# A change to a kernel

A Trainium2 kernel in raw Bass for eight cores. Each change is traced through the code before it is run; then its result is given, and at the end why.

## The inputs

From the reference program:

~~~python
D_MODEL = 1024
BATCH = 4
SEQ = 8192
DEPTH = 4
N_MIXERS = 2
EPS = 1e-6
CHUNK = 128
A_WIDTH = 2 * D_MODEL
A_GROUPS = 8
A_GROUP_DIM = A_WIDTH // A_GROUPS
B_WINDOWS = (2, 4, 8, 16)
B_GROUPS = len(B_WINDOWS)
B_WIDTH = D_MODEL
B_GROUP_DIM = B_WIDTH // B_GROUPS
D_FF = ((8 * D_MODEL + 3 * 256 - 1) // (3 * 256)) * 256
N_A_LAYERS = (DEPTH + 1) // 2
N_B_LAYERS = DEPTH // 2
kernel_name = 'hybrid_gmlp_pool_swiglu_trunk'
def setup_inputs(seed: int = 0) -> dict:
    key = jax.random.key(seed)
    ks = jax.random.split(key, 20)
    f32 = jnp.float32
    d = D_MODEL
    x = jax.random.normal(ks[0], (BATCH, SEQ, d), f32)
    a_w_in = jax.random.normal(ks[1], (N_A_LAYERS, d, 2 * A_WIDTH), f32) * d ** -0.5
    a_ln_g = 1.0 + 0.02 * jax.random.normal(ks[2], (N_A_LAYERS, A_WIDTH), f32)
    a_ln_b = 0.02 * jax.random.normal(ks[3], (N_A_LAYERS, A_WIDTH), f32)
    a_w_s = jnp.tril(jax.random.normal(ks[4], (N_A_LAYERS, A_GROUPS, CHUNK, CHUNK), f32) * CHUNK ** -0.5)
    a_b_s = 1.0 + 0.1 * jax.random.normal(ks[5], (N_A_LAYERS, A_GROUPS, CHUNK), f32)
    a_w_out = jax.random.normal(ks[6], (N_A_LAYERS, A_WIDTH, d), f32) * A_WIDTH ** -0.5
    b_w_in = jax.random.normal(ks[7], (N_B_LAYERS, d, B_WIDTH), f32) * d ** -0.5
    b_w_grp = jax.random.normal(ks[8], (N_B_LAYERS, B_GROUPS, B_GROUP_DIM, B_GROUP_DIM), f32) * B_GROUP_DIM ** -0.5
    b_scale = 1.0 + 0.1 * jax.random.normal(ks[9], (N_B_LAYERS, B_WIDTH), f32)
    b_w_out = jax.random.normal(ks[10], (N_B_LAYERS, B_WIDTH, d), f32) * B_WIDTH ** -0.5
    mix_pre_g = 1.0 + 0.02 * jax.random.normal(ks[11], (DEPTH, d), f32)
    mix_post_g = 1.0 + 0.02 * jax.random.normal(ks[12], (DEPTH, d), f32)
    ffn_pre_g = 1.0 + 0.02 * jax.random.normal(ks[13], (DEPTH, d), f32)
    ffn_post_g = 1.0 + 0.02 * jax.random.normal(ks[14], (DEPTH, d), f32)
    ffn_w_gate = jax.random.normal(ks[15], (DEPTH, d, D_FF), f32) * d ** -0.5
    ffn_w_up = jax.random.normal(ks[16], (DEPTH, d, D_FF), f32) * d ** -0.5
    ffn_w_down = jax.random.normal(ks[17], (DEPTH, D_FF, d), f32) * D_FF ** -0.5
    return {'x': x, 'a_w_in': a_w_in, 'a_ln_g': a_ln_g, 'a_ln_b': a_ln_b,
            'a_w_s': a_w_s, 'a_b_s': a_b_s, 'a_w_out': a_w_out,
            'b_w_in': b_w_in, 'b_w_grp': b_w_grp, 'b_scale': b_scale, 'b_w_out': b_w_out,
            'mix_pre_g': mix_pre_g, 'mix_post_g': mix_post_g,
            'ffn_pre_g': ffn_pre_g, 'ffn_post_g': ffn_post_g,
            'ffn_w_gate': ffn_w_gate, 'ffn_w_up': ffn_w_up, 'ffn_w_down': ffn_w_down}
~~~

## The kernel

This version passes the check below. Parts that the changes do not touch are left out, as marked.

~~~python
import numpy as np
import concourse.bass as bass
import concourse.mybir as mybir
from concourse.bass_utils import run_bass_kernel_spmd
F32 = mybir.dt.float32
BF16 = mybir.dt.bfloat16
I32 = mybir.dt.int32
AF = mybir.ActivationFunctionType
ALU = mybir.AluOpType
AX = mybir.AxisListType
NCORES = 8
# ... lines 12 to 19 stand in the diff
EPS = 1e-6
MAGIC = float(0x5F3759DF)
GC_LNG, GC_LNB, GC_BSC, GC_N = 0, 32, 64, 80
BASE = 16512
PIECE = 8192
W_BYTES = 135168
DN_OFF = NJP * PIECE
class Op:
    __slots__ = ("eng", "fn", "deps", "sig", "sigidx", "dsem", "dval", "pos", "gidx", "clk", "ckey")
    def __init__(self, eng, fn, dsem=None, dval=0):
        self.eng = eng
        self.fn = fn
        self.deps = []
        self.sig = False
        self.sigidx = 0
        self.dsem = dsem
        self.dval = dval
class Sched:
    ENGS = ("pe", "act", "dve", "pool", "sp")
    def __init__(self):
        self.ops = {e: [] for e in self.ENGS}
        self.res = {}
        self.dma_count = {}
        self.eclk = {e: {} for e in self.ENGS}
        self.gcount = 0
    def add(self, eng, fn, reads=(), writes=(), dsem=None, after=()):
        if dsem is not None:
            self.dma_count[dsem] = self.dma_count.get(dsem, 0) + 16
            op = Op(eng, fn, dsem, self.dma_count[dsem])
            op.ckey = ("dma", id(dsem))
# ... lines 50 to 57 left out
        res = self.res
# ... lines 59 to 88 left out
        rkey = op.ckey if op.dsem is None else (op.ckey, op.pos)
# ... lines 90 to 99 left out
    def emit(self, nc, engsem):
# ... lines 101 to 133 left out
        with nc.Block() as block:
# ... lines 135 to 147 left out
            def _(e):
                run("sp", e)
                for sem, cnt in self.dma_count.items():
                    e.wait_ge(sem, cnt)
def split_chunks(n):
    sizes = {0: [4] * (n // 4), 1: [4] * (n // 4 - 2) + [3] * 3, 2: [4] * (n // 4 - 1) + [3] * 2,
             3: [4] * (n // 4) + [3]}[n % 4]
    out = []
    c = 0
    for s in sizes:
        out.append(list(range(c, c + s)))
# ... lines 159 to 175 stand in the diff
    w_dn = dram("w_dn", [4, 128, NJ * D])
    w_av = dram("w_av", [2, 4, 128, 4096])
    w_au = dram("w_au", [2, 4, 128, 4096])
    w_ao = dram("w_ao", [2, 128, 16 * D])
    w_bi = dram("w_bi", [2, 128, KC * D])
    w_bo = dram("w_bo", [2, 128, KC * D])
    w_bg = dram("w_bg", [2, 128, 4 * 2 * 256])
    gains = dram("gains", [16, D])
    gvec_d = dram("gvec", [128, GC_N])
    wsT_d = dram("a_w_sT", [2, 128, 1024])
# ... lines 186 to 192 stand in the diff
            self.esz = 2 if dt == BF16 else 4
            self.off = off
            self.cols = cols
            self.t = nc.alloc_sbuf_tensor_at(name, [128, cols], dt, offset=BASE + off)
        def v(self, c0=0, n=None):
# ... lines 198 to 203 stand in the diff
            lo = self.off + c0 * self.esz
            hi = lo + n * self.esz
            return tuple(range(lo // KG, (hi + KG - 1) // KG))
    o = W_BYTES
    NXR, NHB, NST = 4, 2, 8
    XR = [Buf("XR%d" % i, o + i * 4096, 1024, F32) for i in range(NXR)]
    o += NXR * 4096
    HB = [Buf("HB%d" % i, o + i * 2048, 1024, BF16) for i in range(NHB)]
    o += NHB * 2048
    TMP = Buf("TMP", o, 1024, F32)
    MSA = [Buf("MSA%d" % i, o + i * 2048, 512, F32) for i in range(2)]
    o += 4096
    GPRE = Buf("GPRE", o, 1024, F32)
    o += 4096
    GPOST = Buf("GPOST", o, 1024, F32)
# ... lines 219 to 221 left out
    GREG = o
    G = Buf("G", GREG, NJ * T, BF16)
    SG = Buf("SG", GREG + 24576, 512, F32)
    XP = [Buf("XP%d" % i, GREG + i * 4096, 1024, F32) for i in range(2)]
    U = Buf("U", GREG + 8192, 16 * T, BF16)
    MSA.append(Buf("MSA2", GREG + 24576, 512, F32))
    NP = 3
    PL = [Buf("PL%d" % i, GREG + 12288 + i * 2048, 1024, BF16) for i in range(NP)]
    P = [Buf("P%d" % i, GREG + 12288 + (NP + i) * 2048, 1024, BF16) for i in range(NP)]
# ... lines 231 to 236 left out
    GV = Buf("GV", o, GC_N, F32)
# ... lines 238 to 240 left out
    ST = [Buf("ST%d" % i, o + i * 64, 16, F32) for i in range(NST)]
    o += NST * 64
    assert BASE + o <= 229344, o
    GU = [Buf("GU%d" % i, i * PIECE, 4096, BF16) for i in range(NJP)]
    DN = Buf("DN", DN_OFF, NJ * D, BF16)
    WV = [Buf("WV%d" % i, 16384 + i * PIECE, 4096, BF16) for i in range(4)]
    WU = [Buf("WU%d" % i, 49152 + i * PIECE, 4096, BF16) for i in range(4)]
    WO = Buf("WO", 81920, 16 * D, BF16)
    BIAS = Buf("BIAS", 0, 2048, F32)
    BSB = Buf("BSB", 4096, 1024, F32)
    WSM = Buf("WSM", 8192, 1024, BF16)
    WSA = [Buf("WSA%d" % i, b, 1024, F32) for i, b in enumerate((GREG + 16384, 10240))]
    GP0 = Buf("GP0", 10240, 1024, F32)
    MASK = Buf("MASK", 14336, 128, F32)
    V = [Buf("V%d" % i, 114688 + i * 4096, 2048, BF16) for i in range(4)]
    JV = Buf("JV", 131072, 2048, BF16)
    JK = Buf("JK", 131072, 1024, BF16)
    IDF = Buf("IDF", 131072, 128, F32)
# ... lines 259 to 265 stand in the diff
    engsem = {e: nc.alloc_semaphore("sem_" + e) for e in ("pe", "act", "dve", "pool")}
    sems = {}
    def sem(name):
        if name not in sems:
            sems[name] = nc.alloc_semaphore("s_" + name)
        return sems[name]
    def dma(q, name, out, in_, reads, writes, after=()):
        return S.add(q, lambda e: e.dma_start(out=out, in_=in_), reads, writes, dsem=sem(name), after=after)
    def mm(out, lhsT, rhs, start, stop, reads, writes):
        return S.add("pe", lambda e: e.matmul(out, lhsT=lhsT, rhs=rhs, start=start, stop=stop), reads, writes)
    def act(out, in_, func, reads, writes, scale=None, accum=None):
        kw = {}
        if scale is not None:
            kw["scale"] = scale
        if accum is not None:
            kw["accum_out"] = accum
        return S.add("act", lambda e: e.activation(out=out, in_=in_, func=func, **kw), reads, writes)
    def dve(fn, reads, writes):
        return S.add("dve", fn, reads, writes)
    def kb(b, n=1):
        return tuple(("ps", b + i) for i in range(n))
    def bank(b, n=512):
        return ps[:, b * 512:b * 512 + n]
    rot = {"b": 0, "st": 0, "hb": 0, "nhb": NHB}
# ... lines 290 to 293 left out
    def pair():
        if rot["b"] % 2:
            rot["b"] = (rot["b"] + 1) % 8
        b = rot["b"]
        rot["b"] = (b + 2) % 8
        return b
    def stat():
        rot["st"] = (rot["st"] + 1) % NST
        return rot["st"]
    def hbuf():
        rot["hb"] = (rot["hb"] + 1) % rot["nhb"]
        return rot["hb"]
# ... lines 306 to 321 stand in the diff
    def load_gain(buf, name, r, after=()):
        dma("sp", name, buf.v(), gains[r].partition_broadcast(128), (), buf.k(), after)
    last = {"pe": None, "t": 0, "tr": None, "wl": None}
    cnt = {"xp": len(first.chunks), "xr": 0, "pre": 0, "post": 0}
    def xp_load(after=()):
        q = cnt["xp"]
        if q >= len(pre_list):
            return
        cnt["xp"] = q + 1
        b = XP[q % 2]
        dma("sp", "xp%d" % (q % 2), b.v(), x_in[pre_list[q][1]], (), b.k(), after)
    def xr_load(after=()):
        q = cnt["xr"]
        if q >= len(post_list):
            return None
        cnt["xr"] = q + 1
        t, c = post_list[q]
# ... lines 339 to 345 stand in the diff
        dve(lambda e: e.tensor_scalar(out=x, in0=b.v(0, w), scalar1=EPS * 256.0, scalar2=None, op0=ALU.add), ks, ks)
        dve(lambda e: e.tensor_scalar(out=y.bitcast(I32), in0=x.bitcast(I32), scalar1=-0.5, scalar2=MAGIC,
                                      op0=ALU.mult, op1=ALU.add), ks, ks)
        for a in (3.0, 12.0):
            if w == 1:
                dve(lambda e: e.scalar_tensor_tensor(out=c, in0=y, scalar=y, in1=x, op0=ALU.mult, op1=ALU.mult),
                    ks, ks)
            else:
                dve(lambda e: e.tensor_tensor(out=c, in0=y, in1=y, op=ALU.mult), ks, ks)
# ... lines 355 to 369 stand in the diff
        t, c = pre_list[q]
        xb = XR[q] if t is first else XP[q % 2]
        hb = HB[hbuf()]
        s = stat()
        op = square(xb.v(), xb.k(), hb if t is first else JK, s, 0)
        rstd(s, 1)
        normed(xb, GP0, hb, s, 0)
        if t.idx > 1:
            o_, keys = hcols(t, t.chunks.index(c))
            S.add("sp", lambda e: e.dma_start_transpose(out=o_, in_=hb.v()), hb.k(), keys,
                  dsem=sem("tr%d_%d" % (t.idx % 2, t.chunks.index(c))))
        if t is not first:
            xp_load()
        return op, hb
    def tr0(t, ci, hb):
        o_, keys = hcols(t, ci)
        b = single()
        pb = bank(b).bitcast(BF16)
        for k in range(KC):
            p_, i_ = pb[:, k * 128:(k + 1) * 128], hb.v(k * 128, 128)
            S.add("pe", lambda e, p_=p_, i_=i_: e.transpose(p_, i_, IDN.v()), hb.k(k * 128, 128) + IDN.k(), kb(b))
        return act(o_, pb.rearrange("p (k t) -> p k t", k=KC), AF.Copy, kb(b), keys)
    hq = []
    def hload(i):
        if i - 1 < len(tiles):
            hall(tiles[i - 1])
        if i < len(tiles) and tiles[i].pidx > 0:
            for ci in range(len(tiles[i].chunks)):
# ... lines 398 to 405 stand in the diff
    def hstep():
        if hq:
            hone()
        if hq and hq[0][0].idx <= last["t"] + 1:
            hone()
    def hall(t):
        while hq and hq[0][0] is t:
            hone()
    pending = []
# ... lines 415 to 423 stand in the diff
    def flush():
        if not pending:
            return
        q, t, c = pending[0]
        s, i = stat(), hbuf()
        if t.pidx < npass - 1:
            square(XR[q % NXR].v(), XR[q % NXR].k(), JK if t.kind == "A" and not t.last else HBX[i], s, 0)
            rstd(s, 1)
        finish(s, 0, HBX[i], i)
    def post(b):
        q = cnt["post"]
# ... lines 435 to 456 stand in the diff
            load_gain(GPOST, "gpost", gain_row(t.pidx + 1, True))
        pending.append((q, t, c))
        if t.kind != "B" and not (t.kind == "A" and t.last):
            hstep()
    deferred = []
    todo = []
    def wload(name, buf, c0, n, ap, after=()):
        after = list(after) + ([last["tr"]] if last["tr"] is not None else [])
        last["wl"] = dma("pool", name, buf.v(c0, n), ap, (), buf.k(c0, n), after)
        return last["wl"]
    def ld_gu(l, jp, after=()):
        return wload("gu%d" % jp, GU[jp], 0, 4096, w_gu[l, jp], after)
    def ld_dn(l, q, after=()):
        n = min(4096, NJ * D - q * 4096)
        wload("dn%d" % q, DN, q * 4096, n, w_dn[l][:, q * 4096:q * 4096 + n], after)
    def ld_v(j, q, after=()):
        return wload("av%d" % q, WV[q], 0, 4096, w_av[j, q], after)
    def ld_u(j, q, after=()):
        return wload("au%d" % q, WU[q], 0, 4096, w_au[j, q], after)
    def ld_o(j, q, after=()):
        wload("ao%d" % q, WO, q * 4096, 4096, w_ao[j][:, q * 4096:(q + 1) * 4096], after)
    def ld_bi(j, q):
        wload("bi%d" % q, WBI, q * 4096, 4096, w_bi[j][:, q * 4096:(q + 1) * 4096])
    def ld_bo(j, q):
        wload("bo%d" % q, WBO, q * 4096, 4096, w_bo[j][:, q * 4096:(q + 1) * 4096])
    def ld_b(j, jp):
        if jp == 0:
            dma("sp", "wgf", WGF.v(), w_bg[j], (), WGF.k())
# ... lines 485 to 491 stand in the diff
        dma("sp", "ws", WSA[j].v(), wsT_d[j], (), WSA[j].k())
        dma("sp", "mask", MASK.v(), maskT_d, (), MASK.k())
    def ld_bs(j):
# ... lines 495 to 505 stand in the diff
            deferred.pop(0)()
    def run_todo(op):
        if todo:
            todo.pop(0)([op])
    def tile_f(t):
        last["t"] = t.idx
        rot["nhb"] = NHB
        l, n, h = t.layer, t.n, t.h
        np_ = next_pass(t) if t.last else None
        order = list(range(NJ))
        if t.i == 0 and passes[t.pidx - 1][0] == "A":
            order = list(range(4, 8)) + list(range(0, 4)) + list(range(8, NJ))
        hall(t)
        for jn, j in enumerate(order):
            jp, jj = divmod(j, 2)
            b = pair()
# ... lines 522 to 533 stand in the diff
                        ld_ws(np_[1] // 2)
                        ld_bs(np_[1] // 2)
                    elif 2 <= jp < 6:
                        ld_v(np_[1] // 2, jp - 2)
                else:
                    ld_b(np_[1] // 2, jp)
            if jn == 2 and not deferred:
                flush()
            if jn % 2 == 1:
                run_todo(pe)
                run_deferred()
        hload(t.idx + 2)
# ... lines 546 to 553 stand in the diff
            post(b)
    def setup_ws(j):
        dve(lambda e: e.tensor_tensor(
            out=WSM.v().rearrange("p (g t) -> p g t", g=8), in0=WSA[j].v().rearrange("p (g t) -> p g t", g=8),
            in1=MASK.v().unsqueeze(1).broadcast_to([128, 8, 128]), op=ALU.mult), WSA[j].k() + MASK.k(), WSM.k())
    def setup_bias(j):
        b = pair()
        for hf in range(2):
            mm(bank(b + hf), ONE.v(), WSM.v(hf * 512, 512), True, True, ONE.k() + WSM.k(hf * 512, 512), kb(b + hf))
        for fc in range(16):
            g = fc // 2
            dve(lambda e, fc=fc, g=g: e.scalar_tensor_tensor(
                out=BIAS.v(fc * 128, 128), in0=ps[:, b * 512 + g * 128:b * 512 + (g + 1) * 128],
                scalar=GV.v(GC_LNB + j * 16 + fc, 1), in1=BSB.v(g * 128, 128), op0=ALU.mult, op1=ALU.add),
                kb(b, 2) + GV.k() + BSB.k(g * 128, 128), BIAS.k(fc * 128, 128))
    def ln_v(lo, hi):
        n = hi - lo
        kr = tuple(("ln", i) for ci in range(lo, hi) for i in (4 * ci, 4 * ci + 1, 4 * ci + 2, 4 * ci + 3, 16 + ci))
        ks = tuple(("lnc", ci) for ci in range(lo, hi))
# ... lines 573 to 576 left out
        op(lambda e: e.tensor_reduce(out=c(20), in_=LN.v(4 * lo, 4 * n).rearrange("p (c v) -> p c v", v=4),
                                     axis=AX.X, op=ALU.add), kr)
        op(lambda e: e.tensor_scalar(out=c(20), in0=c(20), scalar1=1.0 / 2048.0, scalar2=None, op0=ALU.mult))
        op(lambda e: e.scalar_tensor_tensor(out=c(24), in0=c(20), scalar=256.0, in1=c(20), op0=ALU.mult,
                                            op1=ALU.mult))
        op(lambda e: e.scalar_tensor_tensor(out=c(28), in0=c(16), scalar=256.0 / 2048.0, in1=c(24), op0=ALU.mult,
                                            op1=ALU.subtract), kr)
        op(lambda e: e.tensor_scalar(out=c(28), in0=c(28), scalar1=0.0, scalar2=EPS * 256.0, op0=ALU.max,
                                     op1=ALU.add))
        op(lambda e: e.tensor_scalar(out=c(32).bitcast(I32), in0=c(28).bitcast(I32), scalar1=-0.5, scalar2=MAGIC,
                                     op0=ALU.mult, op1=ALU.add))
        for a in (3.0, 12.0):
            op(lambda e: e.tensor_tensor(out=c(36), in0=c(32), in1=c(32), op=ALU.mult))
            op(lambda e: e.tensor_tensor(out=c(36), in0=c(36), in1=c(28), op=ALU.mult))
            op(lambda e, a=a: e.scalar_tensor_tensor(out=c(32), in0=c(36), scalar=a, in1=c(32), op0=ALU.subtract,
                                                     op1=ALU.mult, reverse0=True))
        for i in range(lo, hi):
            dve(lambda e, i=i: e.tensor_scalar(out=V[i].v(), in0=V[i].v(), scalar1=LN.v(20 + i, 1),
# ... lines 595 to 602 stand in the diff
        nch = len(t.chunks)
        np_ = next_pass(t) if t.last else None
        npre = len(tiles[t.idx + 1].chunks) if t.pidx == 0 and not t.last else 0
        hall(t)
        if t.i == 0 and t.idx:
            setup_ws(j)
        def v_block(ci, vb):
            b = single()
            for k in range(KC):
                mm(bank(b), h.v(k * T + ci * 128, 128), WV[vb].v(k * 512, 512), k == 0, k == KC - 1,
                   h.k(k * T + ci * 128, 128) + WV[vb].k(k * 512, 512), kb(b))
            return act(V[ci].v(vb * 512, 512), bank(b), AF.Gelu, kb(b),
                       V[ci].k(vb * 512, 512) + (("ln", ci * 4 + vb),), accum=LN.v(ci * 4 + vb, 1))
        def v_square(ci):
            act(JV.v(), V[ci].v(), AF.Square, V[ci].k(), JV.k() + (("ln", 16 + ci),), accum=LN.v(16 + ci, 1))
        if t.idx == 0:
            hb = [pre0()[1]]
            for vb in range(4):
                for ci in range(nch):
                    if vb == 0:
                        if ci > 0 and ci + 1 < nch:
                            hb.append(pre0()[1])
                        tr0(t, ci, hb[ci])
                        if ci == 0:
                            hb.append(pre0()[1])
# ... lines 628 to 633 stand in the diff
            ln_v(0, nch)
        else:
            npl = len(prev.chunks) if prev is not None else 0
            done = 0
            share = {0: (0,) * nch, 3: (1, 2) + (0,) * (nch - 2), 4: (1, 2, 1) + (0,) * (nch - 3)}[npre]
            if t.idx == 1:
                share = (0, 1, 2, 1)
            for ci in range(nch):
# ... lines 642 to 644 left out
                if prev is None:
# ... lines 646 to 650 left out
                want = ((ci + 1) * npl) // nch
                if t.idx == 1 and ci < nch - 1:
                    want = max(0, ci - 1)
                while done < want:
                    b = out_a(prev, done)
                    done += 1
                    if done == want:
                        if ci == nch - 2:
                            ln_v(0, nch - 1)
                        elif ci == nch - 1:
                            ln_v(nch - 1, nch)
# ... lines 662 to 664 left out
            if prev is None:
                ln_v(0, nch)
# ... lines 667 to 669 left out
        def sp(fc):
            g = fc // 2
            b = single()
            for ci in range(nch):
# ... lines 674 to 688 stand in the diff
            ub, uq = divmod(fc, 4)
# ... lines 690 to 698 stand in the diff
            if fc == 2 and prev is not None:
                flush()
            if t.idx == 0:
                if fc in (7, 9):
                    hb1.append(pre0()[1])
                if fc in (2, 4, 11, 13):
                    ci = (2, 4, 11, 13).index(fc)
                    tr0(tiles[1], ci, hb1[ci])
                if fc == 10:
                    load_gain(GPOST, "gpost", gain_row(0, True))
                    load_gain(GPRE, "gpre", gain_row(1, False))
            if np_ is not None and fc == 3:
                ld_gu(np_[1], 6)
        while nsp < 16:
            sp(nsp)
# ... lines 714 to 728 left out
        for ci in range(nch):
            deferred.append(lambda ci=ci: last_out(ci))
    def setup_g(j):
        for g in range(4):
            for eb in range(2):
                c0 = (g * 2 + eb) * 256
# ... lines 735 to 737 left out
    def setup_w2():
        for d in range(8):
            g, db = divmod(d, 2)
            b = pair()
            for eb in range(2):
                c0 = (g * 2 + eb) * 256 + db * 128
                for hf in range(2):
                    r0 = (g * 2 + eb) * D + hf * 512
                    mm(bank(b + hf), WGT.v(c0, 128), WBO.v(r0, 512), eb == 0, eb == 1,
                       WGT.k(c0, 128) + WBO.k(r0, 512), kb(b + hf))
            o_, i_ = W2.v(d * D, D), bank(b, 1024)
            if d % 2:
                act(o_, i_, AF.Copy, kb(b, 2), W2.k(d * D, D))
            else:
                dve(lambda e, o_=o_, i_=i_: e.tensor_copy(out=o_, in_=i_), kb(b, 2), W2.k(d * D, D))
    def out_b(c):
        pl = PL[c % NP]
        return project(lambda k: pl.v(k * 128, 128), lambda k: pl.k(k * 128, 128), KC,
                       lambda k, hf: W2.v(k * D + hf * 512, 512), lambda k, hf: W2.k(k * D + hf * 512, 512))
    def tile_b(t):
        last["t"] = t.idx
        j, h = t.layer // 2, t.h
        np_ = next_pass(t)
        hall(t)
        if t.i == 0:
            rot["nhb"] = len(HBX)
            setup_g(j)
# ... lines 765 to 776 stand in the diff
                    for q in (7, 8):
# ... lines 778 to 802 stand in the diff
        deferred.append(lambda c=c: post(out_b(c)))
        ld_gu(np_[1], 6)
        todo.append(lambda a: None)
        def rest(a):
            for q in (9, 10):
# ... lines 808 to 810 left out
        todo.append(rest)
    wl = []
    def first_loads(vs):
        for _ in range(2):
            xp_load([vs[1]])
        dma("sp", "ws", WSA[0].v(), wsT_d[0], (), WSA[0].k(), [vs[2]])
        dma("sp", "mask", MASK.v(), maskT_d, (), MASK.k())
        dma("sp", "gv", GV.v(), gvec_d, (), GV.k())
        ld_bs(0)
    dve(lambda e: e.memset(ONE.v(), 1.0), (), ONE.k())
    act(JV.v(1024, 1), ONE.v(0, 1), AF.Square, ONE.k(), JV.k(1024, 1))
    xr_load()
    load_gain(GP0, "gp0", gain_row(0, False))
    dma("sp", "idn", IDF.v(), ident_d, (), IDF.k())
    dve(lambda e: e.tensor_copy(out=IDN.v(), in_=IDF.v()), IDF.k(), IDN.k())
    gate = xr_load()
    for _ in range(2):
        xr_load()
    for hf in range(2):
        wload("av0h%d" % hf, WV[0], hf * 2048, 2048, w_av[0, 0][:, hf * 2048:(hf + 1) * 2048], [gate])
# ... lines 831 to 835 left out
    last["wl"] = None
    for t in tiles:
        prev = tiles[t.idx - 1] if t.i > 0 else None
        if t.kind == "A":
            tile_a(t, prev)
        elif t.kind == "F":
# ... lines 842 to 844 left out
    flush()
    S.emit(nc, engsem)
    return nc
def _host_consts():
# ... lines 849 to 864 stand in the diff
    return np.ascontiguousarray(w.reshape(n, 128, -1).transpose(1, 0, 2)).reshape(128, -1)
_NC_CACHE = {}
def _get_nc():
    if "nc" not in _NC_CACHE:
        _NC_CACHE["nc"] = build_nc()
    return _NC_CACHE["nc"]
# ... lines 871 to 877 stand in the diff
        gv[:, GC_LNB + j * 16:GC_LNB + j * 16 + 16] = _cols(np.asarray(a_ln_b[j], f))
        gv[:, GC_BSC + j * 8:GC_BSC + j * 8 + 8] = _cols(np.asarray(b_scale[j], f))
    gains = np.concatenate([np.asarray(a, f) for a in (mix_pre_g, mix_post_g, ffn_pre_g, ffn_post_g)], 0)
    wsT = np.ascontiguousarray(np.transpose(np.asarray(a_w_s, f), (0, 3, 1, 2))).reshape(2, 128, 1024)
    bs = np.ascontiguousarray(np.asarray(a_b_s, f)).reshape(2, 1024)
    gu = np.stack([np.asarray(ffn_w_gate, f).reshape(4, KC, 128, NJP, 256),
                   np.asarray(ffn_w_up, f).reshape(4, KC, 128, NJP, 256)], 0)
    w_gu = np.ascontiguousarray(gu.transpose(1, 4, 3, 0, 2, 5)).reshape(4, NJP, 128, 4096)
    w_dn = np.stack([_rows(np.asarray(ffn_w_down[l], f), NJ) for l in range(4)])
    ain = np.asarray(a_w_in, f).reshape(2, KC, 128, 8, 512).transpose(0, 3, 2, 1, 4)
    w_au = np.ascontiguousarray(ain[:, 0:4]).reshape(2, 4, 128, 4096)
    w_av = np.ascontiguousarray(ain[:, 4:8]).reshape(2, 4, 128, 4096)
    w_ao = np.stack([_rows(np.asarray(a_w_out[j], f), 16) for j in range(2)])
    w_bi = np.stack([_rows(np.asarray(b_w_in[j], f), KC) for j in range(2)])
    w_bo = np.stack([_rows(np.asarray(b_w_out[j], f), KC) for j in range(2)])
    bg = np.asarray(b_w_grp, f).reshape(2, 4, 256, 2, 128)
    w_bg = np.ascontiguousarray(bg.transpose(0, 4, 1, 3, 2)).reshape(2, 128, 2048)
# ... lines 895 to 908 stand in the diff
        in_maps.append(m)
    return in_maps
def kernel(**inputs):
    inputs = {k: np.asarray(v) for k, v in inputs.items()}
    x = inputs["x"].astype(np.float32, copy=False)
    B, Sq, _ = x.shape
    in_maps = _make_in_maps(**inputs)
    nc = _get_nc()
    res = run_bass_kernel_spmd(nc, in_maps, core_ids=list(range(NCORES)))
# ... lines 918 to 924 stand in the diff
~~~

## The check

Each version is built for the chip and then run in the instruction-level simulator with its race detector on. The run must end, and the outputs must be finite and agree with the reference within bounds. A version can fail by a data race, a semaphore race, a deadlock, NaN or inf, wrong values, a read of memory that it has not written, or a refusal by the build. The simulator fills memory that was never written with NaN and refuses most reads of bytes that still belong to an earlier tile.

## Change 1, to the kernel above

~~~diff
--- before.py
+++ after.py
@@ -12,8 +12,10 @@
 D = 1024
 KC = 8
 T = 512
-NCHUNK = 33
-SKIP = 31
+NOWN = 32
+NHALO = 2
+NCHUNK = NOWN + NHALO
+TH = 16
 DFF = 2816
 NJ = DFF // 128
 NJP = NJ // 2
@@ -159,17 +161,20 @@
         c += s
     return out
 class Tile_:
-    def __init__(self, pidx, kind, layer, i, chunks, last):
+    def __init__(self, pidx, kind, layer, i, chunks, last, thin):
         self.pidx, self.kind, self.layer, self.i = pidx, kind, layer, i
-        self.chunks, self.last = chunks, last
-        self.n = len(chunks) * 128
+        self.chunks, self.last, self.thin = chunks, last, thin
+        self.c0 = 128 - TH if thin else 0
+        self.n = len(chunks) * 128 - self.c0
+    def part(self, ci):
+        return (128 - TH, TH) if self.thin and ci == 0 else (0, 128)
 def build_nc():
     nc = bass.Bass("TRN2", target_bir_lowering=False)
     S = Sched()
     def dram(name, shape, dt=F32, kind="ExternalInput"):
         return nc.dram_tensor(name, list(shape), dt, kind=kind).ap()
     x_in = dram("x_in", [NCHUNK, 128, D])
-    y_out = dram("y_out", [NCHUNK, 128, D], kind="ExternalOutput")
+    y_out = dram("y_out", [NOWN, 128, D], kind="ExternalOutput")
     xs = nc.dram_tensor("xs", [NCHUNK, 128, D], F32).ap()
     hs = nc.dram_tensor("hs", [NCHUNK, 128, D], BF16).ap()
     w_gu = dram("w_gu", [4, NJP, 128, 4096])
@@ -186,7 +191,7 @@
     bs_d = dram("a_b_s", [2, 1024])
     maskT_d = dram("maskT", [128, 128])
     ident_d = dram("ident", [128, 128])
-    pm_d = dram("poolm", [128, 3 * 512])
+    pm_d = dram("poolm", [128, 1280])
     KG = 256
     class Buf:
         def __init__(self, name, off, cols, dt):
@@ -198,6 +203,8 @@
             if n is None:
                 n = self.cols - c0
             return self.t[:, c0:c0 + n]
+        def p(self, rows):
+            return self.t[0:rows, :]
         def k(self, c0=0, n=None):
             if n is None:
                 n = self.cols - c0
@@ -259,7 +266,7 @@
     WGF = Buf("WGF", 0, 2048, F32)
     WGT = Buf("WGT", 8192, 2048, BF16)
     WBO = Buf("WBO", 12288, KC * D, BF16)
-    PM = Buf("PM", 49152, 3 * 512, BF16)
+    PM = Buf("PM", 49152, 1280, BF16)
     WBI = Buf("WBI", 57344, KC * D, BF16)
     W2 = Buf("W2", 73728, KC * D, BF16)
     ps = nc.alloc_psum_tensor("ps", [128, 4096], F32)
@@ -306,16 +313,21 @@
     passes = [("A", 0), ("F", 0), ("B", 1), ("F", 1), ("A", 2), ("F", 2), ("B", 3), ("F", 3)]
     npass = len(passes)
     tiles = []
+    begin = (0, 0, 0, 1, 1, 1, 1, 2)
+    part = (True, True, True, False, True, True, True, False)
     for pidx, (kind, layer) in enumerate(passes):
-        cs = split_chunks(NCHUNK)
+        cs = split_chunks(NCHUNK - begin[pidx])
         for i, c in enumerate(cs):
-            tiles.append(Tile_(pidx, kind, layer, i, c, i == len(cs) - 1))
+            tiles.append(Tile_(pidx, kind, layer, i, [x + begin[pidx] for x in c], i == len(cs) - 1,
+                               part[pidx] and i == 0))
     for i, t in enumerate(tiles):
         t.idx = i
         t.h = H[i % 2]
     first = tiles[0]
     pre_list = [(t, c) for t in tiles for c in t.chunks if t.pidx == 0]
-    post_list = [(t, c) for t in tiles for c in t.chunks]
+    post_list = [(t, c) for t in tiles for ci, c in enumerate(t.chunks) if not (t.kind == "B" and t.thin and ci == 0)]
+    def rows(t, c):
+        return t.part(t.chunks.index(c))
     def gain_row(pidx, post):
         kind, layer = passes[pidx][0], passes[pidx][1]
         return (8 if kind == "F" else 0) + (4 if post else 0) + layer
@@ -339,7 +351,8 @@
         b = XR[q % NXR]
         if t.pidx == 0:
             return dma("sp", "xr%d" % (q % NXR), b.v(), x_in[c], (), b.k(), after)
-        return dma("sp", "xr%d" % (q % NXR), b.v(), xs[c], (("xs", c),), b.k(), after)
+        r0, rn = rows(t, c)
+        return dma("sp", "xr%d" % (q % NXR), b.p(rn), xs[c][r0:r0 + rn], (("xs", c),), b.k(), after)
     def rstd(s, w):
         b, ks = ST[s], (("st", s),)
         x, y, c = b.v(2, w), b.v(4, w), b.v(6, w)
@@ -355,15 +368,17 @@
                 dve(lambda e: e.tensor_tensor(out=c, in0=c, in1=x, op=ALU.mult), ks, ks)
             dve(lambda e, a=a: e.scalar_tensor_tensor(out=y, in0=c, scalar=a, in1=y, op0=ALU.subtract,
                                                       op1=ALU.mult, reverse0=True), ks, ks)
-    def square(src, keys, junk, s, col):
-        return act(junk.v(), src, AF.Square, keys, junk.k() + (("st", s),), scale=0.5, accum=ST[s].v(col, 1))
-    def normed(xb, gain, hb, s, col):
-        r = ST[s].v(4 + col, 1)
-        dve(lambda e: e.scalar_tensor_tensor(out=hb.v(), in0=xb.v(), scalar=r, in1=gain.v(), op0=ALU.mult,
+    def square(src, keys, junk, s, col, rn=128):
+        return act(junk.p(rn), src, AF.Square, keys, junk.k() + (("st", s),), scale=0.5,
+                   accum=ST[s].p(rn)[:, col:col + 1])
+    def normed(xb, gain, hb, s, col, rn=128):
+        r = ST[s].p(rn)[:, 4 + col:5 + col]
+        dve(lambda e: e.scalar_tensor_tensor(out=hb.p(rn), in0=xb.p(rn), scalar=r, in1=gain.p(rn), op0=ALU.mult,
                                              op1=ALU.mult), xb.k() + gain.k() + (("st", s),), hb.k())
-    def hcols(t, ci):
-        o_ = t.h.v().rearrange("p (k t) -> p k t", k=KC)[:, :, ci * 128:(ci + 1) * 128]
-        return o_, tuple(x for k in range(KC) for x in t.h.k(k * T + ci * 128, 128))
+    def hcols(t, ci, r0=0, rn=128):
+        c0 = ci * 128 + r0
+        o_ = t.h.v().rearrange("p (k t) -> p k t", k=KC)[:, :, c0:c0 + rn]
+        return o_, tuple(x for k in range(KC) for x in t.h.k(k * T + c0, rn))
     def pre0():
         q = cnt["pre"]
         cnt["pre"] = q + 1
@@ -398,8 +413,9 @@
                 hq.append((tiles[i], ci))
     def hone():
         t, ci = hq.pop(0)
-        o_, keys = hcols(t, ci)
-        in_ = hs[t.chunks[ci]]
+        r0, rn = t.part(ci) if t.kind != "A" else (0, 128)
+        o_, keys = hcols(t, ci, r0, rn)
+        in_ = hs[t.chunks[ci]][r0:r0 + rn]
         last["tr"] = S.add("sp", lambda e: e.dma_start_transpose(out=o_, in_=in_), (("hs", t.chunks[ci]),), keys,
                            dsem=sem("hl%d_%d" % (t.idx % 2, ci)),
                            after=[last["wl"]] if last["wl"] is not None else [])
@@ -415,9 +431,10 @@
     def finish(s, col, hb, i):
         q, t, c = pending.pop(0)
         xb = XR[q % NXR]
+        r0, rn = rows(t, c)
         if t.pidx < npass - 1:
-            normed(xb, GPRE, hb, s, col)
-            dma("sp", "hs%d" % i, hs[c], hb.v(), hb.k(), (("hs", c),))
+            normed(xb, GPRE, hb, s, col, rn)
+            dma("sp", "hs%d" % i, hs[c][r0:r0 + rn], hb.p(rn), hb.k(), (("hs", c),))
         xr_load()
         if q + 1 < len(post_list) and post_list[q + 1][0].pidx != t.pidx and t.pidx + 2 < npass:
             load_gain(GPRE, "gpre", gain_row(t.pidx + 2, False))
@@ -435,22 +452,25 @@
         cnt["post"] = q + 1
         t, c = post_list[q]
         xb, s, i = XR[q % NXR], stat(), hbuf()
-        pv = bank(b, 1024)
+        r0, rn = rows(t, c)
+        pv = ps[0:rn, b * 512:b * 512 + 1024]
         two = bool(pending) and pending[0][1].pidx < npass - 1
         jk = JK if t.kind == "A" and not t.last else HBX[i]
-        square(pv, kb(b, 2), jk, s, 0)
+        square(pv, kb(b, 2), jk, s, 0, rn)
         if two:
             o_ = XR[pending[0][0] % NXR]
-            square(o_.v(), o_.k(), jk, s, 1)
+            ro = rows(*pending[0][1:])[1]
+            square(o_.p(ro), o_.k(), jk, s, 1, ro)
         rstd(s, 2 if two else 1)
-        r = ST[s].v(4, 1)
-        dve(lambda e: e.scalar_tensor_tensor(out=TMP.v(), in0=pv, scalar=r, in1=GPOST.v(), op0=ALU.mult,
+        r = ST[s].p(rn)[:, 4:5]
+        dve(lambda e: e.scalar_tensor_tensor(out=TMP.p(rn), in0=pv, scalar=r, in1=GPOST.p(rn), op0=ALU.mult,
                                              op1=ALU.mult), kb(b, 2) + GPOST.k() + (("st", s),), TMP.k())
-        dve(lambda e: e.tensor_tensor(out=xb.v(), in0=TMP.v(), in1=xb.v(), op=ALU.add), TMP.k() + xb.k(), xb.k())
+        dve(lambda e: e.tensor_tensor(out=xb.p(rn), in0=TMP.p(rn), in1=xb.p(rn), op=ALU.add), TMP.k() + xb.k(),
+            xb.k())
         if t.pidx == npass - 1:
-            dma("sp", "st%d" % (q % NXR), y_out[c], xb.v(), xb.k(), ())
+            dma("sp", "st%d" % (q % NXR), y_out[c - NHALO], xb.v(), xb.k(), ())
         else:
-            dma("sp", "st%d" % (q % NXR), xs[c], xb.v(), xb.k(), (("xs", c),))
+            dma("sp", "st%d" % (q % NXR), xs[c][r0:r0 + rn], xb.p(rn), xb.k(), (("xs", c),))
         if pending:
             finish(s, 1, HBX[i], i)
         if q + 1 < len(post_list) and post_list[q + 1][0].pidx != t.pidx:
@@ -485,7 +505,7 @@
         elif jp in (4, 5):
             ld_bo(j, jp - 4)
         elif jp == 7:
-            wload("pm", PM, 0, 1536, pm_d)
+            wload("pm", PM, 0, 1280, pm_d)
         elif jp in (8, 9):
             ld_bi(j, jp - 8)
     def ld_ws(j):
@@ -495,11 +515,11 @@
         dma("sp", "bs", BSB.v(), bs_d[j].partition_broadcast(128), (), BSB.k())
     def next_pass(t):
         return passes[t.pidx + 1] if t.pidx + 1 < npass else None
-    def project(lhs, lkeys, nk, rhs, rkeys):
+    def project(lhs, lkeys, nk, rhs, rkeys, rn=128):
         b = pair()
         for k in range(nk):
             for hf in range(2):
-                last["pe"] = mm(bank(b + hf), lhs(k), rhs(k, hf), k == 0, k == nk - 1, lkeys(k) + rkeys(k, hf), kb(b + hf))
+                last["pe"] = mm(bank(b + hf)[0:rn, :], lhs(k), rhs(k, hf), k == 0, k == nk - 1, lkeys(k) + rkeys(k, hf), kb(b + hf))
         return b
     def run_deferred():
         if deferred:
@@ -522,12 +542,12 @@
             for hf in range(2):
                 for k in range(KC):
                     c0 = hf * 2048 + k * 256 + jj * 128
-                    pe = mm(bank(b + hf, n), GU[jp].v(c0, 128), h.v(k * T, n), k == 0, k == KC - 1,
-                            GU[jp].k(c0, 128) + h.k(k * T, n), kb(b + hf))
+                    pe = mm(bank(b + hf, n), GU[jp].v(c0, 128), h.v(k * T + t.c0, n), k == 0, k == KC - 1,
+                            GU[jp].k(c0, 128) + h.k(k * T + t.c0, n), kb(b + hf))
             act(SG.v(0, n), bank(b, n), AF.Silu, kb(b), SG.k(0, n))
-            o_, a_, s_ = G.v(j * T, n), bank(b + 1, n), SG.v(0, n)
+            o_, a_, s_ = G.v(j * T + t.c0, n), bank(b + 1, n), SG.v(0, n)
             dve(lambda e, o_=o_, a_=a_, s_=s_: e.tensor_tensor(out=o_, in0=a_, in1=s_, op=ALU.mult),
-                kb(b + 1) + SG.k(0, n), G.k(j * T, n))
+                kb(b + 1) + SG.k(0, n), G.k(j * T + t.c0, n))
             if np_ is not None and jj == 1:
                 if np_[0] == "A":
                     if jp == 1:
@@ -546,8 +566,10 @@
         if np_ is not None and np_[0] == "A":
             hall(tiles[t.idx + 2])
         for ci in range(len(t.chunks)):
-            b = project(lambda k: G.v(k * T + ci * 128, 128), lambda k: G.k(k * T + ci * 128, 128), NJ,
-                        lambda k, hf: DN.v(k * D + hf * 512, 512), lambda k, hf: DN.k(k * D + hf * 512, 512))
+            r0, rn = t.part(ci)
+            cc = ci * 128 + r0
+            b = project(lambda k: G.v(k * T + cc, rn), lambda k: G.k(k * T + cc, rn), NJ,
+                        lambda k, hf: DN.v(k * D + hf * 512, 512), lambda k, hf: DN.k(k * D + hf * 512, 512), rn)
             if np_ is not None and np_[0] == "A":
                 for q in range(4 * ci // 3, min(4, 4 * (ci + 1) // 3)):
                     ld_u(np_[1] // 2, q, [last["pe"]])
@@ -595,8 +617,10 @@
                                                scalar2=LN.v(32 + i, 1), op0=ALU.subtract, op1=ALU.mult),
                 V[i].k() + ks, V[i].k())
     def out_a(t, ci):
-        return project(lambda k: U.v(k * T + ci * 128, 128), lambda k: U.k(k * T + ci * 128, 128), 16,
-                       lambda k, hf: WO.v(k * D + hf * 512, 512), lambda k, hf: WO.k(k * D + hf * 512, 512))
+        r0, rn = t.part(ci)
+        cc = ci * 128 + r0
+        return project(lambda k: U.v(k * T + cc, rn), lambda k: U.k(k * T + cc, rn), 16,
+                       lambda k, hf: WO.v(k * D + hf * 512, 512), lambda k, hf: WO.k(k * D + hf * 512, 512), rn)
     def tile_a(t, prev):
         last["t"] = t.idx
         j, n, h = t.layer // 2, t.n, t.h
@@ -628,6 +652,8 @@
                     op = v_block(ci, vb)
                     if vb == 3:
                         v_square(ci)
+            r0, rn = t.part(0)
+            dma("sp", "xr0", XR[0].p(rn), x_in[0][r0:r0 + rn], (), XR[0].k())
             hb1 = [pre0()[1] for _ in range(2)]
             setup_ws(j)
             setup_bias(j)
@@ -674,15 +700,16 @@
                 mm(bank(b)[:, ci * 128:(ci + 1) * 128], V[ci].v(fc * 128, 128), WSM.v(g * 128, 128), True, True,
                    V[ci].k(fc * 128, 128) + WSM.k(g * 128, 128), kb(b))
             m = MSA[fc % 3]
-            o3 = m.v(0, n).rearrange("p (c t) -> p c t", c=nch)
-            a3 = bank(b, n).rearrange("p (c t) -> p c t", c=nch)
+            nf = nch * 128
+            o3 = m.v(0, nf).rearrange("p (c t) -> p c t", c=nch)
+            a3 = bank(b, nf).rearrange("p (c t) -> p c t", c=nch)
             b3 = BIAS.v(fc * 128, 128).unsqueeze(1).broadcast_to([128, nch, 128])
             dve(lambda e: e.scalar_tensor_tensor(out=o3, in0=a3, scalar=GV.v(GC_LNG + j * 16 + fc, 1), in1=b3,
                                                  op0=ALU.mult, op1=ALU.add),
-                kb(b) + GV.k() + BIAS.k(fc * 128, 128), m.k(0, n))
-            u = U.v(fc * T, n)
-            dve(lambda e: e.tensor_tensor(out=u, in0=m.v(0, n), in1=u, op=ALU.mult),
-                m.k(0, n) + U.k(fc * T, n), U.k(fc * T, n))
+                kb(b) + GV.k() + BIAS.k(fc * 128, 128), m.k(0, nf))
+            u = U.v(fc * T + t.c0, n)
+            dve(lambda e: e.tensor_tensor(out=u, in0=m.v(t.c0, n), in1=u, op=ALU.mult),
+                m.k(0, nf) + U.k(fc * T + t.c0, n), U.k(fc * T + t.c0, n))
         lag = 8 if t.i == 0 else 3 if nch == 4 else 5
         nsp = 0
         for fc in range(16):
@@ -690,9 +717,9 @@
             b = single()
             for k in range(KC):
                 c0 = k * 512 + uq * 128
-                mm(bank(b, n), WU[ub].v(c0, 128), h.v(k * T, n), k == 0, k == KC - 1,
-                   WU[ub].k(c0, 128) + h.k(k * T, n), kb(b))
-            op = act(U.v(fc * T, n), bank(b, n), AF.Gelu, kb(b), U.k(fc * T, n))
+                mm(bank(b, n), WU[ub].v(c0, 128), h.v(k * T + t.c0, n), k == 0, k == KC - 1,
+                   WU[ub].k(c0, 128) + h.k(k * T + t.c0, n), kb(b))
+            op = act(U.v(fc * T + t.c0, n), bank(b, n), AF.Gelu, kb(b), U.k(fc * T + t.c0, n))
             while nsp <= fc - lag or (nsp < fc and nsp < 16 - (15 - fc) * 2 - 2):
                 sp(nsp)
                 nsp += 1
@@ -765,12 +792,12 @@
             wl.extend([lambda a, q=q: ld_dn(np_[1], q, a) for q in range(3)])
             wl.extend([lambda a, q=q: ld_gu(np_[1], q, a) for q in range(6)])
         for ci, c in enumerate(t.chunks):
-            b = pair()
-            for k in range(KC):
-                for hf in range(2):
-                    mm(bank(b + hf), h.v(k * T + ci * 128, 128), WBI.v(k * D + hf * 512, 512), k == 0, k == KC - 1,
-                       h.k(k * T + ci * 128, 128) + WBI.k(k * D + hf * 512, 512), kb(b + hf))
-            op = act(P[c % NP].v(), bank(b, 1024), AF.Copy, kb(b, 2), P[c % NP].k())
+            r0, rn = t.part(ci)
+            cc = ci * 128 + r0
+            pos = c - begin[t.pidx] - 1
+            b = project(lambda k: h.v(k * T + cc, rn), lambda k: h.k(k * T + cc, rn), KC,
+                        lambda k, hf: WBI.v(k * D + hf * 512, 512), lambda k, hf: WBI.k(k * D + hf * 512, 512), rn)
+            op = act(P[c % NP].p(rn), ps[0:rn, b * 512:b * 512 + 1024], AF.Copy, kb(b, 2), P[c % NP].k())
             if ci == len(t.chunks) - 1:
                 hload(t.idx + 2)
                 if t.last:
@@ -778,25 +805,30 @@
                         ld_gu(np_[1], q)
             if ci == 0:
                 hall(tiles[t.idx + 1])
-            if c == 0:
+            if pos < 0:
+                continue
+            if pos == 0:
                 flush()
-            elif c == 1:
+            elif pos == 1:
                 setup_w2()
-            if c > 0:
+            if pos > 0:
                 post(out_b(c - 1))
-            if wl and (ci == 1 or c == 2):
+            if wl and (ci == 1 or pos == 1):
                 wl.pop(0)([op])
             b = pair()
-            pm = 1024 if c == 0 else 0
+            pm, pq = (640, 1152) if c == NHALO else (0, 512)
             pc, pp = P[c % NP], P[(c - 1) % NP]
+            np_rows = TH if pos == 0 else 128
+            if pos == 0:
+                pq += 64
             for fc in range(8):
                 g = fc // 2
                 o_ = ps[:, b * 512 + fc * 128:b * 512 + (fc + 1) * 128]
-                mm(o_, pc.v(fc * 128, 128), PM.v(pm + g * 128, 128), True, c == 0,
+                mm(o_, pc.v(fc * 128, 128), PM.v(pm + g * 128, 128), True, False,
                    pc.k(fc * 128, 128) + PM.k(), kb(b + fc // 4))
-                if c > 0:
-                    mm(o_[:, 0:16], pp.v(fc * 128, 128), PM.v(512 + g * 128, 16), False, True,
-                       pp.k(fc * 128, 128) + PM.k(), kb(b + fc // 4))
+                mm(o_[:, 0:16], pp.p(np_rows)[:, fc * 128:(fc + 1) * 128],
+                   PM.p(np_rows)[:, pq + g * 16:pq + (g + 1) * 16], False, True,
+                   pp.k(fc * 128, 128) + PM.k(), kb(b + fc // 4))
             act(PL[c % NP].v(), bank(b, 1024), AF.Copy, kb(b, 2), PL[c % NP].k())
         if not t.last:
             return
@@ -849,16 +881,22 @@
     s = np.arange(128)[:, None]
     t = np.arange(128)[None, :]
     maskT = (s <= t).astype(np.float32)
-    wins = (2, 4, 8, 16)
-    pm = np.zeros((3, 128, 4, 128), np.float32)
-    for g, w in enumerate(wins):
-        band = ((s <= t) & (s > t - w)).astype(np.float32)
-        pm[0, :, g, :] = band / w - np.eye(128, dtype=np.float32)
-        bandp = ((s - 128) > (t - w)).astype(np.float32)
-        pm[1, :, g, :] = bandp / w
-        cnt = np.minimum(t + 1, w).astype(np.float32)
-        pm[2, :, g, :] = band / cnt - np.eye(128, dtype=np.float32)
-    return maskT, pm.reshape(3, 128, 512)
+    pms = []
+    for first in (True, False):
+        pm = np.zeros((128, 1280), np.float32)
+        for g, w in enumerate((2, 4, 8, 16)):
+            band = ((s <= t) & (s > t - w)).astype(np.float32)
+            prev = ((s - 128) > (t - w)).astype(np.float32)[:, :16] / w
+            cnt = np.minimum(t + 1, w).astype(np.float32)
+            pm[:, g * 128:(g + 1) * 128] = band / w - np.eye(128, dtype=np.float32)
+            pm[:, 512 + g * 16:528 + g * 16] = prev
+            pm[:TH, 576 + g * 16:592 + g * 16] = prev[128 - TH:]
+            pm[:, 640 + g * 128:768 + g * 128] = band / (cnt if first else w) - np.eye(128, dtype=np.float32)
+            if not first:
+                pm[:, 1152 + g * 16:1168 + g * 16] = prev
+                pm[:TH, 1216 + g * 16:1232 + g * 16] = prev[128 - TH:]
+        pms.append(pm)
+    return maskT, pms
 def _cols(v):
     return np.ascontiguousarray(v.reshape(-1, 128).T)
 def _rows(w, n):
@@ -871,7 +909,7 @@
 def _make_in_maps(x, a_w_in, a_ln_g, a_ln_b, a_w_s, a_b_s, a_w_out, b_w_in, b_w_grp, b_scale, b_w_out,
                   mix_pre_g, mix_post_g, ffn_pre_g, ffn_post_g, ffn_w_gate, ffn_w_up, ffn_w_down):
     f = np.float32
-    maskT, pm = _host_consts()
+    maskT, pms = _host_consts()
     gv = np.zeros((128, GC_N), f)
     for j in range(2):
         gv[:, GC_LNG + j * 16:GC_LNG + j * 16 + 16] = _cols(np.asarray(a_ln_g[j], f))
@@ -895,14 +933,12 @@
     shared = {"w_gu": w_gu, "w_dn": w_dn, "w_av": w_av, "w_au": w_au, "w_ao": w_ao, "w_bi": w_bi, "w_bo": w_bo,
               "w_bg": w_bg, "gains": gains, "gvec": gv, "a_w_sT": wsT, "a_b_s": bs, "maskT": maskT,
               "ident": np.eye(128, dtype=f)}
-    pm_mid = pm.copy()
-    pm_mid[2] = pm_mid[0]
-    pms = [np.ascontiguousarray(np.transpose(a[[0, 1, 2]], (1, 0, 2))).reshape(128, 1536) for a in (pm, pm_mid)]
     in_maps = []
     for core in range(NCORES):
         b, half = core // 2, core % 2
-        start = half * SKIP * 128
-        xw = np.ascontiguousarray(x[b, start:start + NCHUNK * 128, :])
+        xw = np.zeros((NCHUNK * 128, D), f)
+        lo = (half * NOWN - NHALO) * 128
+        xw[max(-lo, 0):] = x[b, max(lo, 0):lo + NCHUNK * 128, :]
         m = dict(shared)
         m["x_in"] = xw.reshape(NCHUNK, 128, D)
         m["poolm"] = pms[half]
@@ -918,7 +954,6 @@
     out = np.empty((B, Sq, D), np.float32)
     for core in range(NCORES):
         b, half = core // 2, core % 2
-        y = res.results[core]["y_out"].reshape(NCHUNK * 128, D)
-        lo = NCHUNK * 128 if half else 0
-        out[b, lo:lo + (NCHUNK - 2 * half) * 128, :] = y[2 * half * 128:]
+        y = res.results[core]["y_out"].reshape(NOWN * 128, D)
+        out[b, half * NOWN * 128:(half + 1) * NOWN * 128, :] = y
     return out
~~~

### Trace

1. The hunks in order.
   - Constants: 34 chunks, 2 of them halo; TH=16.
   - `Tile_` gains `thin`, `c0`, `part`. y_out has 32 chunks. poolm and PM have 1280 columns. `Buf.p(rows)` is new.
   - Passes start at `begin`, and `post_list` skips the thin B chunk.
   - In `post` and `finish`, with `square` and `normed` as they call them, and in `xr_load` after pass 0, the XR, ST, HB, TMP, JK, hs and xs operands are cut to 16 rows for a thin chunk; `hone`'s transposes outside A tiles are cut to 16 columns.
   - `project` takes `rn`. G, U and h columns start at `t.c0`. There is one extra reload of XR[0].
   - tile_b uses `pos` and a 16-row previous P. Host constants, inputs and gathering change.

2. Are the tile sizes legal? `split_chunks(34)` gives seven 4s and two 3s, `split_chunks(33)` six 4s and three 3s, and `split_chunks(32)` eight 4s. A thin first tile has c0=112 and n=512-112=400. `G.v(j * T + t.c0, n)` ends exactly at (j+1)*512. The `share` table knows npre 0, 3 and 4, which are the only values met. Tile 1 uses (0, 1, 2, 1), which sums to 4, the size of tile 2. This closes.

3. Does each pass find its rows in hs and xs? Pass 0 writes rows 112:128 of chunk 0. Pass 1 reads those and rewrites them. Pass 2 takes hs[0][112:128] and posts chunks 1 to 33. Pass 3 covers chunk 1 in full, so pass 4 can transpose all of hs[1] for V (`if t.kind != "A" else (0, 128)`). Pass 4 posts the last 16 rows of chunk 1, passes 5 and 6 read just those, and pass 7 begins at chunk 2. `y_out[c - NHALO]` spans 0 to 31. No row of hs or xs is read unwritten.

4. Is the thin transpose legal? It has 16 rows of bf16 in DRAM and an SBUF destination at column 112, which is 224 bytes = 7*32. The Trainium skill's DMA page asks for a 2-byte dtype, a multiple of 16 and 32-byte alignment. All three hold.

5. Residual of chunk 0: `pre0` squares and norms the full XR[0], and its post must add rows 112:128 held on partitions 0:16. `dma("sp", "xr0", XR[0].p(rn), x_in[0][r0:r0 + rn], (), XR[0].k())` comes after all four pre0 calls of tile 0. It names XR[0]'s keys as a write, so it is recorded behind the two readers, which themselves followed the first xr0 load. The tracking body is left out, but the printed keys cover the overlap.

6. PSUM in thin projections: lhsT has 16 columns, so out is `bank(b + hf)[0:rn, :]` on partitions 0:16. `pv` reads ps[0:16] over the same two banks. start=True comes first for each bank. Fine.

7. Pool matrices: pass 2, c=1, pos=0 gives pm=0 and pq=512+64=576, where the host puts `prev[128 - TH:]` in rows 0:16. At c=2, pq=1152 with 128 rows. Pass 6, c=2, pos=0 gives pq=1216, also filled. For the first half these columns are zero and the halo activations are finite: x is zero, with EPS in both norms. The last slice ends at 1216+64=1280. Each group is started by `True, False` and its first 16 columns are added to by `False, True`. Correct.

8. Loads queued in `wl`: nine are needed. Pops come at ci==1 of nine tiles plus once at pos==1, which makes ten. setup_w2 at pos 1 precedes the first out_b. The GU loads start only after three DN loads, in the same order as before.

9. Statistics slots. `square(..., rn)` now writes only `ST[s].p(rn)[:, col:col + 1]`, but `rstd` still uses `b.v(0, w)`, all 128 partitions. Which value lies on partitions 16 to 127? The first post comes in tile 1: `want = max(0, ci - 1)` gives 0, 0, 1, then 4 at ci=3. By ci=2, pre0 has run four times for tile 0 and four times for tile 1, taking ST slots 1 to 7 and 0. Each wrote column 0 on all 128 partitions. post(q=0) has nothing pending and w=1. It reads stale but finite column 0. Column 0 is safe.

10. Next, post(q=1) at ci=3. No flush intervenes: the printed one in tile_a is at fc==2, after the ci loop. (The call to post sits in left-out lines by this loop, and `done` and `b` serve it.) `pending[0]` is chunk 0 of the thin tile, so `two` is true and `ro = rows(...)[1]` = 16. `square(o_.p(ro), o_.k(), jk, s, 1, ro)` writes column 1 on partitions 0:16 only. Then `rstd(s, 2)` issues `tensor_scalar(out=x, in0=b.v(0, w), ...)` with w=2, reading columns 0 and 1 on 128 partitions.

11. Who wrote column 1 on partitions 16 to 127 earlier? pre0 calls `square(..., s, 0)` and `rstd(s, 1)`, touching columns 0, 2, 4 and 6. Flush uses column 0. The post before it used w=1. ST lies in its own range near the top of SBUF, not aliased by the printed buffers. The only printed memset is on ONE. Lines 831 to 835 are left out and show no sign of ST either way. So 112 partitions of column 1 hold the simulator's NaN fill, and the add puts NaN into column 3.

12. Does it reach an output? `x.bitcast(I32)` seeds y, then c=y*y*x is NaN and y becomes NaN in column 5 for partitions 16 to 127. `normed(..., rn)` reads `ST[s].p(rn)`, rows 0:16, so the result would stay correct. The NaN turns up on the way, in DVE results. Later thin chunks meet column 1 already written in full by ordinary posts, so this happens in the first round only.

13. Other places: `begin` is a closure variable of build_nc, `rows(*pending[0][1:])` unpacks (t, c), and `junk.p(rn)` matches its source width. Host slices: half 0 has lo=-256 and fills xw[256:]; half 1 starts at 30*128 and takes 34 chunks to 8192. All fit.

14. Weighing: addresses, rows, ordering and constants hold. The one fault is certain on every schedule: the width-2 rstd at the second post reads ST column 1 on 112 partitions that no printed line has written. The data are NaN and the arithmetic carries NaN through several DVE instructions, though not to y_out. The forecast is a stop on NaN on the way. A label as an unwritten read is the near alternative, and a pass remains possible only if the check looks at outputs alone or a hidden line fills ST.

Verdict before the run: it produces NaN or inf (chance of passing: 21 in 100).

### Result

The version read memory that it had not written, or went out of bounds.

~~~text
RuntimeError: Attempt to read data for sbuf tensor ST5_80 (id: 43) accessed memory that's partially uninitialized
~~~

## Trying a fix

Steps 10 and 11 found it: ST5 is likely the slot of post(q=1), whose column 1 is written on 16 partitions and read on 128. A repair can give that column a finite start; a memset before all squares covers every slot and both columns, whatever the row mix.

~~~diff
--- before.py
+++ after.py
@@ -851,4 +851,6 @@
         ld_bs(0)
     dve(lambda e: e.memset(ONE.v(), 1.0), (), ONE.k())
+    for si in range(NST):
+        dve(lambda e, si=si: e.memset(ST[si].v(0, 2), 1.0), (), (("st", si),))
     act(JV.v(1024, 1), ONE.v(0, 1), AF.Square, ONE.k(), JV.k(1024, 1))
     xr_load()
~~~

Columns 0 and 1 of all eight slots now hold 1.0 before the first square, so the width-2 `rstd` reads only written, finite data, and `normed` still takes just the rows that squares wrote. The `("st", si)` keys order each memset before the accumulator writes. The eight new instructions take no space. The remaining risk is a fault that the stop hid, in the XR[0] reload, the thin transposes or the pool pass; the printed rows and columns of these close. Chance of passing: 80 in 100.

The patched version passed the check.

The pass confirms that unwritten bytes in column 1 of the ST slots were the only obstacle to this check; the patched version was not run on a chip. The memsets only quiet the check: the used rows get the same values as before. That ST5 belongs to post(q=1) leans on left-out lines. Nothing of the change is given up, at the price of eight memsets at the start. Running `rstd` on each column's own rows is another place to mend.

## Why change 1 failed

The deciding rule comes from the check's text, which lists a read of memory that the version has not written; for a VectorE operand, as in `rstd`, it holds whether the bytes are used or not. Before the change `square` wrote `ST[s].v(col, 1)`, all 128 partitions, so no slot was half filled. The Trainium skill's VectorE page makes each partition lane an independent pipeline, so junk in the other lanes reaches no used row: by that rule the read would do no harm to the used rows on a chip (not run).

The trace in hindsight. The trace reached the real cause, but expected NaN arithmetic where the read itself was refused. Step 10 decided it, with step 11 up to its last clause. Step 11 is false in "the add puts NaN into column 3", and step 12 in "The NaN turns up on the way, in DVE results": the refused read comes before any result. Step 14 repeats the error in "the arithmetic carries NaN through several DVE instructions" and in its forecast of a stop on NaN; the unwritten read that it ranked second is what happened. The eight `pre0` calls of step 9 end on slot 0. By `share` (0, 1, 2, 1) three more for tile 2 up to ci=2, with post(q=0), take slots 1 to 4, so post(q=1) takes ST5 if the `pre0` of ci=3 comes after it, which left-out lines decide. Steps 9 and 10 rested on left-out lines for the calls of `post`, and step 11 for the absence of another ST write. The failing run bears out that last point: no hidden line had filled the slot. The patched version passed with nothing else altered, so no second fault lay behind this one in the check.

To carry over. When a change narrows the partitions that a producer writes, check each consumer of that tile for its old full height, on its first use of each column; a checker that refuses unwritten reads stops there even if the extra rows are never used.
